# A change to a kernel

A Trainium2 kernel in Tile. Each change is traced through the code before it is run; then its result is given, and at the end why.

## The inputs

From the reference program:

~~~python
D_MODEL = 1024
BATCH = 1
SEQ = 512
DEPTH = 1
SB_HEADS = 8
SB_HEAD_DIM = 64
SB_WIDTH = SB_HEADS * SB_HEAD_DIM
SB_BLOCK = 128
GDN_HEADS = 4
GDN_HEAD_DIM = 128
GDN_WIDTH = GDN_HEADS * GDN_HEAD_DIM
GDN_CHUNK = 64
CONV_K = 4
EPS = 1e-6
SPLIT_SIZES = (3 * SB_WIDTH, SB_WIDTH, 3 * GDN_WIDTH, GDN_WIDTH, GDN_HEADS, GDN_HEADS, D_MODEL, D_MODEL)
N_IN = 3 * SB_WIDTH + SB_WIDTH + 3 * GDN_WIDTH + GDN_WIDTH + 2 * GDN_HEADS + 2 * D_MODEL
DIFF_HEADS = 4
DIFF_HEAD_DIM = 64
DIFF_WIDTH = DIFF_HEADS * 2 * DIFF_HEAD_DIM
FOX_HEADS = 8
FOX_HEAD_DIM = 64
FOX_WIDTH = FOX_HEADS * FOX_HEAD_DIM
MIX_WIDTH = DIFF_WIDTH + FOX_WIDTH
IN_COLS = 3 * DIFF_WIDTH + 3 * FOX_WIDTH + FOX_HEADS
D_FF = 4 * D_MODEL
N_BUCKETS = 32
MAX_DISTANCE = 128
Q_BLOCK = 128
NEG = -1e30
_drawn_inputs = setup_inputs
def setup_inputs(seed=0):
    out = dict(first_inputs(seed))
    for name, value in second_inputs(seed + 1).items():
        if name != "x":
            out[name + "_2"] = value
    return out
def setup_inputs(seed=0):
    import zlib
    import numpy as np
    out = dict(_drawn_inputs(seed))
    spreads = {}
    factors = {'b_f_2': 39.216, 'lam_q1_2': 26.158, 'lam_k1_2': 2.782, 'lam_q2_2': 8.0, 'lam_k2_2': 8.0}
    for name, (base, spread) in spreads.items():
        noise = np.random.default_rng([zlib.crc32(name.encode()), seed]).standard_normal(out[name].shape)
        drawn = base * np.exp(spread * noise) if base else spread * noise
        out[name] = __import__('jax').numpy.asarray(drawn.astype(out[name].dtype))
    for name, factor in factors.items():
        out[name] = (out[name] * factor).astype(out[name].dtype)
    return out
~~~

## The kernel

This version passes the check below. Parts that the changes do not touch are left out, as marked.

~~~python
import math
from contextlib import ExitStack
import concourse.bass as bass
import concourse.tile as tile
from concourse import mybir
from concourse._compat import with_exitstack
F32 = mybir.dt.float32
F32R = mybir.dt.float32r
AF = mybir.ActivationFunctionType
ALU = mybir.AluOpType
P = 128
S = 512
D = 1024
NT = S // P
KD = D // P
EPS = 1e-6
NEG = -1e30
HB = 8
HD = 64
HG = 4
HF = 4
N_BUCKETS = 32
MAX_DISTANCE = 128
LAMBDA_INIT = 0.8 - 0.6 * math.exp(0.0)
GD = 128
class Net:
    def __init__(self, ctx, tc, a, out):
        self.ctx, self.tc, self.nc, self.a, self.out = ctx, tc, tc.nc, a, out
        self.n = 0
        self.banks = {}
    def nm(self, s):
        self.n += 1
        return f"{s}_{self.n}"
    def t(self, pool, shape, dt, tag, bufs=1):
        return pool.tile(list(shape), dt, tag=tag, bufs=bufs, name=self.nm(tag))
    def tmp(self, tag, n=S, dt=F32):
        return self.t(self.tp, [P, n], dt, tag, self.bufs.get(tag, 1))
    def small(self, n, tag="sm", bufs=16):
        return self.t(self.tp, [P, n], F32, tag, bufs)
    def bank(self, tag):
        pool, n = self.banks[tag]
        return self.t(pool, [P, S], F32, tag, n)
    def psum(self, ctx, **banks):
        pool = ctx.enter_context(
            self.tc.tile_pool(name=self.nm("ps"), bufs=1, space=bass.MemoryType.PSUM)
        )
        self.banks.update({tag: (pool, n) for tag, n in banks.items()})
    def consts(self):
        nc, a = self.nc, self.a
        cp = self.cp
        c = lambda n, shape, dt=F32: cp.tile(list(shape), dt, tag=n, name=n)
        self.ones = c("ones", [P, P])
        nc.gpsimd.memset(self.ones, 1.0)
        self.ident = c("ident", [P, P])
        nc.gpsimd.affine_select(
            out=self.ident, in_=self.ones, pattern=[[-1, P]], compare_op=ALU.is_equal,
            fill=0.0, base=0, channel_multiplier=1,
        )
        self.le = c("le", [P, P])
        nc.gpsimd.affine_select(
            out=self.le, in_=self.ones, pattern=[[1, P]], compare_op=ALU.is_ge,
            fill=0.0, base=0, channel_multiplier=-1,
        )
        self.gt = c("gt", [P, P])
        nc.gpsimd.affine_select(
            out=self.gt, in_=self.ones, pattern=[[-1, P]], compare_op=ALU.is_gt,
            fill=0.0, base=0, channel_multiplier=1,
        )
        self.ones_r = c("ones_r", [P, P], F32R)
        nc.vector.tensor_copy(self.ones_r, self.ones)
        self.nones_r = c("nones_r", [P, P], F32R)
        nc.vector.tensor_scalar(self.nones_r, self.ones, -1.0, None, ALU.mult)
        self.ntri_r = c("ntri_r", [P, P], F32R)
        tr = c("tr", [P, P])
        nc.vector.tensor_add(tr, self.gt, self.ident)
        nc.vector.tensor_scalar(self.ntri_r, tr, -1.0, None, ALU.mult)
        self.eps = c("eps", [P, 1])
        nc.gpsimd.memset(self.eps, EPS)
        self.lnqs = c("lnqs", [P, 1])
        nc.gpsimd.memset(self.lnqs, -0.5 * math.log(GD))
        self.pair = {}
        for s in (16, 32):
            m = c(f"pair{s}", [P, P])
            nb = P // (2 * s)
            v = m.rearrange("p (n w) -> p n w", w=2 * s)
            nc.gpsimd.memset(m, 0.0)
            o = self.ones.rearrange("p (n w) -> p n w", w=2 * s)[:, :, s:]
            nc.gpsimd.affine_select(
                out=v[:, :, s:], in_=o, pattern=[[-2 * s, nb], [0, s]],
                compare_op=ALU.is_ge, fill=0.0, base=0, channel_multiplier=1,
            )
            nc.gpsimd.affine_select(
                out=v[:, :, s:], in_=v[:, :, s:], pattern=[[2 * s, nb], [0, s]],
                compare_op=ALU.is_gt, fill=0.0, base=s, channel_multiplier=-1,
            )
            self.pair[s] = m
        self.blk8 = c("blk8", [P, 8])
        nc.vector.tensor_reduce(
            out=self.blk8, in_=self.ident.rearrange("p (g b) -> p b g", b=8),
            axis=mybir.AxisListType.X, op=ALU.add,
        )
    def bcast_row(self, ap, n, tag, bufs=1):
        t = self.t(self.cp, [P, n], F32, tag, bufs)
        self.nc.sync.dma_start(out=t, in_=ap.unsqueeze(0).to_broadcast([P, n]))
        return t
    def load_w(self, src, r0, c0, n=256, extra=None, nk=4):
        nc = self.nc
        ne = extra[1] if extra else 0
        rows = slice(r0, r0 + nk * P)
        raw = self.t(self.wp, [P, nk, n + ne], F32, "raw", 3)
        nc.sync.dma_start(
            out=raw[:, :, :n], in_=src[rows, c0:c0 + n].rearrange("(k p) n -> p k n", p=P)
        )
        if extra:
            nc.sync.dma_start(
                out=raw[:, :, n:],
                in_=src[rows, extra[0]:extra[0] + ne].rearrange("(k p) n -> p k n", p=P),
            )
        hi = self.t(self.wp, [P, nk, n + ne], F32R, "whi", 2)
        lo = self.t(self.wp, [P, nk, n + ne], F32R, "wlo", 2)
        with self.tc.high_priority():
            nc.scalar.copy(hi, raw)
            nc.vector.tensor_sub(lo, raw, hi.bitcast(F32))
        return hi, lo
    def load_cols(self, src, c0, rows=D, n=256, extra=None):
        nk = 1024 // n
        return [self.load_w(src, r0, c0, n, extra, nk) for r0 in range(0, rows, nk * P)]
    def mm3(self, ps, pairs, first=True):
        nc = self.nc
        n = len(pairs)
        for i, (lh, ll, rh, rl) in enumerate(pairs):
            nc.tensor.matmul(ps, lh, rh, start=(first and i == 0), stop=False, skip_group_check=not first)
            nc.tensor.matmul(ps, lh, rl, start=False, stop=False, skip_group_check=not first)
            nc.tensor.matmul(ps, ll, rh, start=False, stop=(i == n - 1), skip_group_check=not first)
    @staticmethod
    def ktiles(w):
        b = 0
        for wh, wl in w:
            yield b, wh, wl
            b += wh.shape[1]
    def proj_b(self, w, j, rhs, n0=0, n1=S, ps=None):
        ps = self.bank("mm") if ps is None else ps
        rh, rl = rhs
        c = slice(j * P, (j + 1) * P)
        self.mm3(ps[:, n0:n1], [
            (wh[:, k, c], wl[:, k, c], rh[:, b + k, n0:n1], rl[:, b + k, n0:n1])
            for b, wh, wl in self.ktiles(w) for k in range(wh.shape[1])
        ])
        return ps
    def proj_a(self, w, t, lhs, n):
        ps = self.bank("mm")
        lh, ll = lhs
        c = slice(t * P, (t + 1) * P)
        self.mm3(ps[:, :n], [
            (lh[:, b + k, c], ll[:, b + k, c], wh[:, k, :n], wl[:, k, :n])
            for b, wh, wl in self.ktiles(w) for k in range(wh.shape[1])
        ])
        return ps
    def split_ps(self, hi, lo, ps, scale=None):
        nc = self.nc
        if scale is None:
            nc.scalar.copy(hi, ps)
            nc.vector.tensor_sub(lo, ps, hi.bitcast(F32))
        else:
            nc.scalar.activation(hi, ps, AF.Copy, scale=scale)
            nc.vector.scalar_tensor_tensor(
                out=lo, in0=ps, scalar=scale, in1=hi.bitcast(F32), op0=ALU.mult, op1=ALU.subtract
            )
    def sigmoid(self, s, x):
        nc = self.nc
        nc.scalar.activation(s, x, AF.Abs)
        nc.scalar.activation(s, s, AF.Exp, scale=-1.0)
        nc.scalar.activation(s, s, AF.Ln, bias=1.0)
        nc.vector.scalar_tensor_tensor(out=s, in0=x, scalar=0.0, in1=s, op0=ALU.min, op1=ALU.subtract)
        nc.scalar.activation(s, s, AF.Exp)
    def silu(self, x, tag):
        s = self.tmp(tag)
        self.sigmoid(s, x)
        self.nc.vector.tensor_mul(x, x, s)
    def rstd(self, ss, n, d):
        nc = self.nc
        l = self.small(n)
        nc.scalar.activation(l, ss, AF.Ln, bias=self.eps, scale=1.0 / d)
        r = self.small(n)
        nc.scalar.activation(r, l, AF.Exp, scale=-0.5)
        return r
    def norm_T(self, x, wb, hT, t, bank="t"):
        nc = self.nc
        h = self.t(self.wp, [P, D], F32, "h", 2)
        ss = self.small(1)
        nc.scalar.activation(h, x, AF.Square, accum_out=ss)
        r = self.rstd(ss, 1, D)
        nc.vector.scalar_tensor_tensor(out=h, in0=x, scalar=r, in1=wb, op0=ALU.mult, op1=ALU.mult)
        for g in range(2):
            ps = self.bank(bank)
            for j in range(4):
                f = (4 * g + j) * P
                nc.tensor.transpose(ps[:, j * P:(j + 1) * P], h[:, f:f + P], self.ident)
            o = (slice(None), slice(4 * g, 4 * g + 4), slice(t * P, (t + 1) * P))
            self.split_ps(hT[0][o], hT[1][o], ps.rearrange("p (k n) -> p k n", k=4))
    def block1(self):
        nc, tc, a = self.nc, self.tc, self.a
        with ExitStack() as ctx:
            lp = ctx.enter_context(tc.tile_pool(name="l1", bufs=1))
            self.lp = lp
            self.tp = ctx.enter_context(tc.tile_pool(name="l1t", bufs=1))
            self.psum(ctx, mm=2, o=1)
            self.bufs = {"g": 4, "l": 2, "av": 2, "ah": 2, "al": 2, "gsb": 2, "sgt": 1}
            wb = self.bcast_row(a["pre_norm_w"][0], D, "nw")
            self.new_hT()
            with ExitStack() as c2:
                self.psum(c2, t=5)
                for t in range(NT):
                    self.norm_T(self.x[:, t], wb, self.hT, t)
                self.g_proj()
                self.g_chain()
            self.sgd = self.t(self.dp, [2, KD // 2, P, 2, S], F32, "sgd")
            self.merges(range(3))
            with ExitStack() as c2:
                self.psum(c2, z=5)
                self.sb()
            self.tail1()
    def g_proj(self):
        nc, a, lp = self.nc, self.a, self.lp
        w_in = a["w_in"][0]
        hT = self.hT
        cw = self.t(lp, [48, P], F32, "cw")
        nc.scalar.dma_start(out=cw, in_=a["conv_w"][0].rearrange("i (c p) -> (i c) p", p=P))
        self.taps = self.t(lp, [P, 48], F32, "taps")
        ps = self.bank("t")
        nc.tensor.transpose(ps[:, :48], cw, self.ident[:48, :48])
        nc.vector.tensor_copy(self.taps, ps[:, :48])
        al = self.bcast_row(a["a_log"][0], HG, "al")
        dt = self.bcast_row(a["dt_bias"][0], HG, "dt")
        self.gnw = self.bcast_row(a["gdn_norm_w"][0], GD, "gnw")
        self.gate = self.t(lp, [P, NT, S], F32, "s8")
        ab = self.t(lp, [P, NT, 8], F32, "ab")
        for u in range(2):
            w = self.load_cols(w_in, 3584 + 256 * u, extra=(4096, 8) if u == 0 else None)
            n = 264 if u == 0 else 256
            for t in range(NT):
                ps = self.proj_a(w, t, hT, n)
                nc.scalar.copy(self.gate[:, t, u * 256:(u + 1) * 256], ps[:, :256])
                if u == 0:
                    nc.vector.tensor_copy(ab[:, t, :], ps[:, 256:264])
        for c in range(NT):
            self.silu(self.gate[:, c], "g")
            gw = self.gate[:, c].rearrange("p (h d) -> p h d", h=HG)
            nc.gpsimd.tensor_tensor(
                out=gw, in0=gw, in1=self.gnw.unsqueeze(1).to_broadcast([P, HG, GD]), op=ALU.mult
            )
        N = NT * HG
        v3 = lambda t: t.rearrange("p (c h) -> p c h", h=HG)
        bc = lambda t: t.unsqueeze(1).to_broadcast([P, NT, HG])
        nea = self.small(HG)
        nc.scalar.activation(nea, al, AF.Exp)
        az = self.small(2 * N, "az", 2)
        z = az.rearrange("p (w c h) -> p w c h", w=2, h=HG)
        nc.vector.tensor_tensor(out=z[:, 0], in0=ab[:, :, 0:4], in1=bc(dt), op=ALU.add)
        nc.vector.tensor_scalar(z[:, 1], ab[:, :, 4:8], -1.0, None, ALU.mult)
        l = self.small(2 * N, "az", 2)
        nc.vector.scalar_tensor_tensor(out=l, in0=az, scalar=-1.0, in1=az, op0=ALU.mult, op1=ALU.min)
# ... lines 263 to 271 left out
        self.kq = self.t(self.big, [P, HG, 2, S], F32, "xr")
        self.vT = self.t(lp, [P, HG, S], F32, "s1")
        dst = {
            "k": (2560, 4, lambda h: self.kq[:, h, 0, :]),
# ... lines 276 to 318 left out
    def g_chain(self):
        nc, tc, a, lp = self.nc, self.tc, self.a, self.lp
        N = NT * HG
# ... lines 322 to 324 left out
        ps = self.bank("t")
# ... lines 326 to 343 left out
        M = self.t(lp, [P, NT, HG, P], F32, "s1")
# ... lines 345 to 390 left out
        B = 16
        mb = self.t(lp, [P, B, B], F32, "mb")
        md_ap = md
        src = bass.AP(tensor=md_ap.tensor, offset=md_ap.offset, ap=[[B * P + B, P], [P, B], [1, B]])
        nc.sync.dma_start(out=mb, in_=src)
        X = self.t(lp, [P, B, B], F32, "X")
# ... lines 397 to 419 left out
        E = self.t(lp, [P, NT, HG, P], F32, "s7")
# ... lines 421 to 444 left out
        H = P // 2
# ... lines 446 to 512 left out
        for c in range(NT):
# ... lines 514 to 519 left out
            self.split_ps(self.oT[0][:, :, ck], self.oT[1][:, :, ck], v4(ps))
    def qk_tile(self, pool, tag, bufs, w_in, cq, ck):
        qk = self.t(pool, [P, 4, S], F32R, tag, bufs)
        for i, (c0, scale) in enumerate(((ck, None), (cq, HD ** -0.5))):
            w = self.load_cols(w_in, c0, n=P)
            ps = self.proj_b(w, 0, self.hT)
            b = 2 * (1 - i)
            self.split_ps(qk[:, b], qk[:, b + 1], ps, scale)
        return qk
    def sb(self):
        nc, a, lp = self.nc, self.a, self.lp
        w_in = a["w_in"][0]
        hT = self.hT
        v = self.t(self.big, [P, 2, NT, S], F32R, "xr")
        for u in range(2):
            w = self.load_cols(w_in, 1024 + 256 * u)
            for t in range(NT):
                ps = self.proj_a(w, t, hT, 256)
                c = slice(u * 256, (u + 1) * 256)
                self.split_ps(v[:, 0, t, c], v[:, 1, t, c], ps[:, :256])
        self.osb = (self.t(lp, [P, HG, S], F32R, "s5"), self.t(lp, [P, HG, S], F32R, "s8"))
        def prep(p):
            qk = self.qk_tile(lp, f"s{3 + p % 2}", 1, w_in, P * p, 512 + P * p)
            w = self.load_cols(w_in, 1536 + P * p, n=P)
            ps = self.proj_b(w, 0, hT)
            g = self.tmp("gsb")
            self.sigmoid(g, ps)
            nc.vector.tensor_mul(g, g, ps)
            return qk, g
        pairs = [prep(0), prep(1)]
        for p in range(HG):
            for e in range(2):
                self.sb_head(p, e, *pairs[p], v)
            if p + 2 < HG:
                pairs.append(prep(p + 2))
            if p == 1:
                self.merges(range(3, 4))
    SBG = (((3, 0, 256), (2, 256, 256)), ((1, 0, 384),), ((0, 0, 512),))
    def sb_head(self, p, e, qk, gate, v):
        nc, lp = self.nc, self.lp
        pe = slice(e * HD, (e + 1) * HD)
# ... lines 561 to 590 left out
        ps = self.bank("o")
        order = (2, 1, 0)
        nmm = 0
        for gi in order:
# ... lines 595 to 609 left out
            for kb, o, w in grp:
# ... lines 611 to 614 left out
                )
            hi = self.tmp("ah", n, F32R)
            lo = self.tmp("al", n, F32R)
            nc.gpsimd.tensor_scalar(hi, av[:, :n], 1.0, 0.0, ALU.mult, ALU.add)
            nc.vector.tensor_sub(lo, av[:, :n], hi.bitcast(F32))
            vc = slice(p * P, (p + 1) * P)
            for kb, o, w in grp:
                for vi, part in ((0, hi), (0, lo), (1, hi)):
                    nmm += 1
                    nc.tensor.matmul(
# ... lines 625 to 630 left out
        nc.vector.tensor_sub(self.osb[1][pe, p], o, self.osb[0][pe, p].bitcast(F32))
    def merges(self, units):
        nc, a = self.nc, self.a
        w_in = a["w_in"][0]
        for u in units:
            for which, c0 in enumerate((4104, 5128)):
                w = self.load_cols(w_in, c0 + 256 * u)
                for j in range(2):
                    ps = self.proj_b(w, j, self.hT)
                    s = self.tmp("sgt")
                    self.sigmoid(s, ps)
                    nc.sync.dma_start(out=self.sgd[which, u, :, j], in_=s)
    def tail1(self):
        nc, a, lp = self.nc, self.a, self.lp
        mg = [(self.t(lp, [P, 4, S], F32R, f"s{i}"), self.t(lp, [P, 4, S], F32R, f"s{j}")) for i, j in ((2, 3), (4, 6))]
        for u in range(4):
            prod = []
            for which, (wb, oT) in enumerate((("w_branch_sb", self.osb), ("w_branch_gdn", self.oT))):
                sg = self.t(self.wp, [P, 2, S], F32, "h", 2)
                nc.sync.dma_start(out=sg, in_=self.sgd[which, u])
                wm = self.load_cols(a[wb][0], 256 * u, rows=512)
                for j in range(2):
                    ps = self.proj_b(wm, j, oT)
                    nc.vector.tensor_mul(sg[:, j], sg[:, j], ps)
                prod.append(sg)
            for j in range(2):
                k = 2 * u + j
                m = prod[0][:, j]
                nc.vector.tensor_add(m, m, prod[1][:, j])
                hi, lo = mg[k // 4][0][:, k % 4], mg[k // 4][1][:, k % 4]
                nc.scalar.copy(hi, m)
                nc.vector.tensor_sub(lo, m, hi.bitcast(F32))
        self.x = self.t(self.big, [P, NT, D], F32, "xr")
        for t in range(NT):
            nc.sync.dma_start(out=self.x[:, t], in_=a["x"][0, t * P:(t + 1) * P, :])
        pw = self.bcast_row(a["post_norm_w"][0], D, "nw")
        self.out_proj(
            a["w_out"][0],
            lambda k, t: (mg[k // 4][0][:, k % 4, t * P:(t + 1) * P], mg[k // 4][1][:, k % 4, t * P:(t + 1) * P]),
            pw, (("s5", 1), ("s8", 1)), "l",
        )
    def out_proj(self, w, lhs, pw, ytags, sqtag):
        nc = self.nc
        yt = [self.t(self.lp, [P, 2, D], F32, tag, bufs) for tag, bufs in ytags]
        y = lambda t: yt[t // 2][:, t % 2]
        ss = self.small(NT * 4, "ss", 2)
        for u in range(4):
            wu = self.load_cols(w, 256 * u)
            for t in range(NT):
                ps = self.bank("mm")
                self.mm3(ps[:, :256], [
                    (*lhs(k, t), wu[k // 4][0][:, k % 4], wu[k // 4][1][:, k % 4]) for k in range(KD)
                ])
                sq = self.tmp(sqtag, 256)
                i = t * 4 + u
                nc.scalar.activation(sq, ps[:, :256], AF.Square, accum_out=ss[:, i:i + 1])
                c = slice(256 * u, 256 * (u + 1))
                nc.vector.tensor_mul(y(t)[:, c], ps[:, :256], pw[:, c])
        for t in range(NT):
            s1 = self.small(1)
            nc.vector.tensor_reduce(out=s1, in_=ss[:, 4 * t:4 * t + 4], axis=mybir.AxisListType.X, op=ALU.add)
            r = self.rstd(s1, 1, D)
            x = self.x[:, t]
            nc.vector.scalar_tensor_tensor(out=x, in0=y(t), scalar=r, in1=x, op0=ALU.mult, op1=ALU.add)
    def block2(self):
        nc, tc, a = self.nc, self.tc, self.a
        with ExitStack() as ctx:
            self.lp = ctx.enter_context(tc.tile_pool(name="l2", bufs=1))
            self.tp = ctx.enter_context(tc.tile_pool(name="l2t", bufs=1))
            self.psum(ctx, mm=2, z=2, t=2, o=2)
            self.bufs = {"s": 6}
            wb = self.bcast_row(a["ln_attn_pre_2"][0], D, "nw")
            self.new_hT()
            for t in range(NT):
                self.norm_T(self.x[:, t], wb, self.hT, t)
            self.tables2()
            self.attn2()
    def new_hT(self):
        self.hT = (self.t(self.big, [P, KD, S], F32R, "hTh"), self.t(self.big, [P, KD, S], F32R, "hTl"))
    def tables2(self):
        nc, a, lp = self.nc, self.a, self.lp
        lv = self.tmp("s", 4 * HD)
        lq = lv.rearrange("p (w v d) -> p w v d", w=2, v=2)
        for v, names in enumerate((("lam_q1_2", "lam_q2_2"), ("lam_k1_2", "lam_k2_2"))):
            for w, name in enumerate(names):
                nc.sync.dma_start(out=lq[:, w, v], in_=a[name][0].unsqueeze(0).to_broadcast([P, HD]))
        pr = self.tmp("s", 2 * HD)
        pv = pr.rearrange("p (w d) -> p w d", w=2)
        nc.vector.tensor_mul(pv, lq[:, :, 0], lq[:, :, 1])
        le = self.small(2)
        nc.vector.tensor_reduce(out=le, in_=pv, axis=mybir.AxisListType.X, op=ALU.add)
        nc.scalar.activation(le, le, AF.Exp)
        self.nlam = self.t(lp, [P, 1], F32, "nlam")
        nc.vector.tensor_scalar(self.nlam, le[:, 0:1], -1.0, -LAMBDA_INIT, ALU.mult, ALU.add)
        nc.vector.tensor_add(self.nlam, self.nlam, le[:, 1:2])
        self.sg = self.t(lp, [P, 1], F32, "sg")
        nc.sync.dma_start(out=self.sg, in_=a["subln_g_2"][0].unsqueeze(1))
        nc.vector.tensor_scalar(self.sg, self.sg, 1.0 - LAMBDA_INIT, None, ALU.mult)
        self.mean_r = self.t(lp, [P, P], F32R, "mean_r")
        nc.vector.tensor_scalar(self.mean_r, self.ones, 1.0 / (2 * HD), None, ALU.mult)
        NB = N_BUCKETS
        rb = self.t(lp, [NB + 1, HF], F32, "rb")
        nc.sync.dma_start(out=rb[:NB], in_=a["rel_bias_2"])
        nc.gpsimd.memset(rb[NB:], NEG)
        rw = self.t(self.tp, [NB + 1, HF, P], F32, "s", 6)
        nc.vector.tensor_copy(rw, rb.unsqueeze(2).to_broadcast([NB + 1, HF, P]))
        W = S + P
        oh = self.t(self.wp, [NB + 1, W], F32, "h", 2)
        nc.sync.dma_start(out=oh, in_=a["onehot"])
        self.bias = self.t(lp, [P, HF, S], F32, "bias")
        for h in range(HF):
            r = self.t(self.wp, [P, W], F32, "h", 2)
            for c0, c1 in ((0, S), (S, W)):
                ps = self.bank("t")
                nc.tensor.matmul(ps[:, :c1 - c0], rw[:, h], oh[:, c0:c1], start=True, stop=True)
                nc.scalar.copy(r[:, c0:c1], ps[:, :c1 - c0])
            rd = self.t(self.dp, [P, W], F32, f"rd{h}")
            nc.sync.dma_start(out=rd, in_=r)
            nc.sync.dma_start(
                out=self.bias[:, h],
                in_=bass.AP(tensor=rd.tensor, offset=rd.offset + P - 1, ap=[[W - 1, P], [1, S]]),
            )
    def attn2(self):
        nc, a, lp = self.nc, self.a, self.lp
        w_in = a["w_in_2"][0]
        hT = self.hT
        def values(c0, extra=None):
            v = self.t(lp, [P, 2, NT, S], F32R, "v", 2)
            ex = None
            if extra:
                ex = self.t(lp, [P, NT, extra[1]], F32, "fl")
            for u in range(2):
                w = self.load_cols(w_in, c0 + 256 * u, extra=extra if u == 0 else None)
                n = 256 + (extra[1] if extra and u == 0 else 0)
                for t in range(NT):
                    ps = self.proj_a(w, t, hT, n)
                    c = slice(u * 256, (u + 1) * 256)
                    self.split_ps(v[:, 0, t, c], v[:, 1, t, c], ps[:, :256])
                    if n > 256:
                        nc.vector.tensor_copy(ex[:, t], ps[:, 256:n])
            return v, ex
        self.aT = []
        for hf in range(2):
            t = self.t(lp, [P, 2, 2 * hf + 2, 2 * P], F32R, f"aT{hf}")
            z = self.tmp("s", P)
            nc.gpsimd.memset(z, 0.0)
            for w in range(2):
                nc.vector.tensor_copy(t[:, w, 2 * hf + 1, 0:P], z)
            self.aT.append(t)
        mixd = self.t(lp, [P, 2, HF, S], F32R, "mixd")
        dv, _ = values(2 * S)
        qk = lambda c0, p: self.qk_tile(lp, "qk", 3, w_in, c0 + P * p, c0 + S + P * p)
        tiles = [qk(0, 0), qk(0, 1), qk(0, 2)]
        done = None
        for h in range(HF):
            po = self.diff_head(h, tiles[h], dv)
            if done:
                self.diff_norm(*done, mixd)
            done = (h, po)
            if h == 0:
                tiles.append(qk(0, 3))
            if h == 1:
                fv, fl = values(5 * S, extra=(6 * S, 2 * HF))
            if h == 2:
                tiles = tiles[:4] + [qk(3 * S, 0)]
                self.fox_cum(fl)
            if h == 3:
                tiles.append(qk(3 * S, 1))
                self.diff_norm(*done, mixd)
        mixf = self.t(lp, [P, 2, HF, S], F32R, "v", 2)
        for p in range(HF):
            for e in range(2):
                self.fox_head(p, e, tiles[4 + p], fv, mixf)
            if p + 2 < HF:
                tiles.append(qk(3 * S, p + 2))
        pw = self.bcast_row(a["ln_attn_post_2"][0], D, "nw")
        mix = lambda k: (mixd if k < 4 else mixf)
        self.out_proj(
            a["w_out_2"][0],
            lambda k, t: tuple(mix(k)[:, w, k % 4, t * P:(t + 1) * P] for w in range(2)),
            pw, (("qk", 3), ("qk", 3)), "s",
        )
    def scores(self, qk, pe, i):
        ps = self.bank("z")
        n = max(2 * P, (i + 1) * P)
        qc = slice(i * P, (i + 1) * P)
        self.mm3(ps[:, :n], [(qk[pe, 0, qc], qk[pe, 1, qc], qk[pe, 2, :n], qk[pe, 3, :n])])
        return ps
    def softmax(self, ps, bias, n, s1):
        nc = self.nc
        s = self.tmp("s")
        m = self.small(1)
        nc.vector.tensor_tensor_reduce(
            s[:, :n], ps[:, :n], bias, -1.0, 3.0e38, ALU.add, ALU.min, m
        )
        nc.scalar.activation(s[:, :n], s[:, :n], AF.Exp, bias=m, scale=-1.0, accum_out=s1)
        return s
    def transposed(self, p, i):
        nc = self.nc
        ps = self.bank("t")
        for kb in range(i + 1):
            c = slice(kb * P, (kb + 1) * P)
            nc.tensor.transpose(ps[:, c], p[:, c], self.ident)
        a = self.aT[i // 2]
        c = slice((i % 2) * P, (i % 2 + 1) * P)
        n = (i + 1) * P
        self.split_ps(a[:, 0, :i + 1, c], a[:, 1, :i + 1, c], ps[:, :n].rearrange("p (k q) -> p k q", q=P))
    def weighted(self, po, v, vc, hf):
        nc = self.nc
        a = self.aT[hf]
        nk = 2 * hf + 2
        for kb in range(nk):
            for x, (vi, ai) in enumerate(((0, 0), (0, 1), (1, 0))):
                nc.tensor.matmul(
                    po[:, 2 * P * hf:2 * P * (hf + 1)], v[:, vi, kb, vc], a[:, ai, kb],
                    start=(hf == 0 and kb == 0 and x == 0), stop=(kb == nk - 1 and x == 2),
                    skip_group_check=True,
                )
    def diff_head(self, h, qk, dv):
        nc = self.nc
        po = None
        for i in range(NT):
            n = (i + 1) * P
            sums = self.small(2)
            p = []
            for w in range(2):
                ps = self.scores(qk, slice(w * HD, (w + 1) * HD), i)
                p.append(self.softmax(ps, self.bias[:, h, S - n:], n, sums[:, w:w + 1]))
            r = self.small(2)
            nc.vector.reciprocal(r, sums)
            nc.vector.tensor_scalar(r[:, 1:2], r[:, 1:2], self.nlam, None, ALU.mult)
            nc.vector.tensor_scalar(p[1][:, :n], p[1][:, :n], r[:, 1:2], None, ALU.mult)
            nc.vector.scalar_tensor_tensor(
# ... lines 864 to 876 left out
        sq = r
# ... lines 878 to 880 left out
        hi, lo = t[:, 0], t[:, 1]
        nc.scalar.copy(hi, sq)
        nc.vector.tensor_sub(lo, sq, hi.bitcast(F32))
        ps = self.bank("o")
        nc.tensor.matmul(ps, self.mean_r, hi, start=True, stop=False)
        nc.tensor.matmul(ps, self.mean_r, lo, start=False, stop=True)
        nc.scalar.activation(r, ps, AF.Ln, bias=self.eps)
# ... lines 888 to 891 left out
    def fox_cum(self, fl):
        nc, a, lp = self.nc, self.a, self.lp
        F = 2 * HF
        N = NT * F
# ... lines 896 to 904 left out
        ps = self.bank("t")
# ... lines 906 to 915 left out
        ps = self.bank("t")
        for c in range(NT):
            nc.tensor.transpose(ps[:F, c * P:(c + 1) * P], self.cum[:, c], self.ident)
        row = self.t(self.tp, [F, S], F32, "s", 6)
        nc.scalar.activation(row, ps[:F], AF.Copy, scale=-1.0)
        self.rowd = self.t(self.dp, [F, S], F32, "rowd")
        nc.sync.dma_start(out=self.rowd, in_=row)
    def fox_head(self, pr, e, qk, fv, mixf):
        nc = self.nc
        pe = slice(e * HD, (e + 1) * HD)
        h = 2 * pr + e
        nck = self.t(self.wp, [P, S], F32, "h", 2)
        nc.sync.dma_start(out=nck, in_=self.rowd[h].unsqueeze(0).to_broadcast([P, S]))
        po = None
        fbs = self.t(self.lp, [P, NT, S], F32, "bias")
        for i in range(NT):
            n = (i + 1) * P
            fb = fbs[:, i]
            nc.scalar.activation(fb[:, :n], nck[:, :n], AF.Identity, bias=self.cum[:, i, h:h + 1])
            d = fb[:, n - P:n]
            nc.gpsimd.affine_select(
                out=d, in_=d, pattern=[[-1, P]], compare_op=ALU.is_ge, fill=NEG, base=0, channel_multiplier=1
            )
            ps = self.scores(qk, pe, i)
            s1 = self.small(1)
            p = self.softmax(ps, fb[:, :n], n, s1)
            r = self.small(1)
            nc.vector.reciprocal(r, s1)
            nc.vector.tensor_scalar(p[:, :n], p[:, :n], r, None, ALU.mult)
            self.transposed(p, i)
            if i % 2:
                if po is None:
                    po = self.bank("o")
                self.weighted(po, fv, slice(pr * P, (pr + 1) * P), i // 2)
        self.split_ps(mixf[pe, 0, pr], mixf[pe, 1, pr], po[pe, :])
    def mlp(self):
        nc, tc, a = self.nc, self.tc, self.a
        w_up, w_down = a["w_up_2"][0], a["w_down_2"][0]
        KF = w_up.shape[1] // P
        with ExitStack() as ctx:
            lp = ctx.enter_context(tc.tile_pool(name="l3", bufs=1))
            self.lp = self.tp = lp
            self.psum(ctx, mm=4, o=4)
            self.bufs = {"s": 4, "uh": 5, "ul": 5}
            wb = self.bcast_row(a["ln_mlp_pre_2"][0], D, "nw")
            pw = self.bcast_row(a["ln_mlp_post_2"][0], D, "nw")
            self.new_hT()
            for t in range(NT):
                self.norm_T(self.x[:, t], wb, self.hT, t, "o")
            us = []
            for u in range(KF // 2):
                w = self.load_cols(w_up, 256 * u)
                bank = [None, None]
                if u == 0:
                    for n0 in (0, S // 2):
                        for j in range(2):
                            bank[j] = self.proj_b(w, j, self.hT, n0, n0 + S // 2, bank[j])
                for j in range(2):
                    ps = bank[j] if u == 0 else self.proj_b(w, j, self.hT)
                    ut = self.t(lp, [P, S], F32, f"u{2 * u + j}")
                    nc.scalar.activation(ut, ps, AF.Relu)
                    nc.vector.tensor_mul(ut, ut, ps)
                    us.append(ut)
            y0 = self.t(lp, [P, NT, S], F32, "y0")
            ss = self.small(2 * NT, "ss", 2)
            H = D // 2
            for half in range(2):
                acc = [self.bank(b) for b in (("o",) * 4 if half == 0 else ("mm",) * 4)]
                hc = slice(half * H, (half + 1) * H)
                last = KF - 4 if half else KF
                pend = []
                for k2 in range(0, KF, 2):
                    wh, wl = self.load_w(w_down, k2 * P, half * H, n=H, nk=2)
                    for k in (k2, k2 + 1):
                        uh = self.tmp("uh", dt=F32R)
                        ul = self.tmp("ul", dt=F32R)
                        nc.scalar.copy(uh, us[k])
                        nc.vector.tensor_sub(ul, us[k], uh.bitcast(F32))
                        step = (k, uh, ul, wh[:, k - k2], wl[:, k - k2])
                        if k < last:
                            for t in range(NT):
                                self.down(acc[t], step, t, KF)
                        else:
                            pend.append(step)
                for t in range(NT):
                    for step in pend:
                        self.down(acc[t], step, t, KF)
                    sq = self.tmp("s")
                    nc.scalar.activation(sq, acc[t], AF.Square, accum_out=ss[:, 2 * t + half:2 * t + half + 1])
                    y = y0[:, t] if half == 0 else self.tmp("s")
                    nc.vector.tensor_mul(y, acc[t], pw[:, hc])
                    if half == 0:
                        continue
                    s1 = self.small(1)
                    nc.vector.tensor_add(s1, ss[:, 2 * t:2 * t + 1], ss[:, 2 * t + 1:2 * t + 2])
                    r = self.rstd(s1, 1, D)
                    for v, c in ((y0[:, t], slice(0, H)), (y, hc)):
                        nc.vector.scalar_tensor_tensor(
                            out=v, in0=v, scalar=r, in1=self.x[:, t, c], op0=ALU.mult, op1=ALU.add
                        )
                        nc.sync.dma_start(out=self.out[0, t * P:(t + 1) * P, c], in_=v)
    def down(self, acc, step, t, KF):
        nc = self.nc
        k, uh, ul, wh, wl = step
        c = slice(t * P, (t + 1) * P)
        nc.tensor.matmul(acc, uh[:, c], wh, start=(k == 0), stop=False)
        nc.tensor.matmul(acc, uh[:, c], wl, start=False, stop=False)
        nc.tensor.matmul(acc, ul[:, c], wh, start=False, stop=(k == KF - 1))
    def build(self, upto=2):
        tc, ctx, nc, a = self.tc, self.ctx, self.nc, self.a
        self.cp = ctx.enter_context(tc.tile_pool(name="const", bufs=1))
        self.wp = ctx.enter_context(tc.tile_pool(name="w", bufs=1))
        self.big = ctx.enter_context(tc.tile_pool(name="big", bufs=1))
        self.tp = self.wp
        self.dp = ctx.enter_context(tc.tile_pool(name="dram", bufs=1, space=bass.MemoryType.DRAM))
        nc.scalar.preload_act_table_set("natural_log_exp_and_others")
        x = self.t(self.big, [P, NT, D], F32, "xr")
        for t in range(NT):
            nc.sync.dma_start(out=x[:, t], in_=a["x"][0, t * P:(t + 1) * P, :])
        self.consts()
        self.x = x
        self.block1()
        if upto == 1:
            for t in range(NT):
                nc.sync.dma_start(out=self.out[0, t * P:(t + 1) * P, :], in_=self.x[:, t])
            return
        self.block2()
        self.mlp()
def onehot():
    import numpy as np
    W = S + P
    d = S - 1 - np.arange(W)
    half = N_BUCKETS // 2
    large = half + np.floor(
        np.log(np.maximum(d, 1) / half) / math.log(MAX_DISTANCE / half) * (N_BUCKETS - half) + 1e-9
    )
    b = np.where(d < half, d, np.minimum(large, N_BUCKETS - 1)).astype(np.int64)
    b = np.where(d < 0, N_BUCKETS, b)
    m = np.zeros((N_BUCKETS + 1, W), np.float32)
    m[b, np.arange(W)] = 1.0
    return m
@with_exitstack
def kernel_body(ctx: ExitStack, tc: tile.TileContext, ins: dict, out: bass.AP):
    Net(ctx, tc, ins, out).build()
_INS = [
    "x", "pre_norm_w", "post_norm_w", "w_in", "conv_w", "a_log", "dt_bias", "gdn_norm_w", "w_branch_sb",
    "w_branch_gdn", "w_out", "ln_attn_pre_2", "w_in_2", "b_f_2", "lam_q1_2", "lam_k1_2", "lam_q2_2", "lam_k2_2",
    "subln_g_2", "rel_bias_2", "w_out_2", "ln_attn_post_2", "ln_mlp_pre_2", "w_up_2", "w_down_2", "ln_mlp_post_2",
]
def kernel(**inputs):
# ... lines 1066 to 1075 left out
    for name, a in arrays.items():
        aps[name] = nc.dram_tensor(f"in_{name}_dram", a.shape, _mybir.dt.from_np(a.dtype), kind="ExternalInput").ap()
    shape = arrays["x"].shape
    out = nc.dram_tensor("out_0_dram", shape, _mybir.dt.float32, kind="ExternalOutput").ap()
    with _tile.TileContext(nc) as tc:
        kernel_body(tc, aps, out)
    r = _run(nc, [{f"in_{n}_dram": a for n, a in arrays.items()}], core_ids=[0])
    return r.results[0]["out_0_dram"]
~~~

## The check

Each version is built for the chip and then run in the instruction-level simulator with its race detector on. The run must end, and the outputs must be finite and agree with the reference within bounds. A version can fail by a data race, a semaphore race, a deadlock, NaN or inf, wrong values, a read of memory that it has not written, or a refusal by the build. The simulator fills memory that was never written with NaN and refuses most reads of bytes that still belong to an earlier tile. Tile gives a tile its slot at its first write; tiles of one tag take their slots in the order in which the code first writes them, while other ready work may be reordered; a deadlock over slots is found when the kernel is built.

## Change 1, to the kernel above

~~~diff
--- before.py
+++ after.py
@@ -36,7 +36,7 @@
     def tmp(self, tag, n=S, dt=F32):
         return self.t(self.tp, [P, n], dt, tag, self.bufs.get(tag, 1))
     def small(self, n, tag="sm", bufs=16):
-        return self.t(self.tp, [P, n], F32, tag, bufs)
+        return self.t(self.wp, [P, n], F32, tag, bufs)
     def bank(self, tag):
         pool, n = self.banks[tag]
         return self.t(pool, [P, S], F32, tag, n)
@@ -101,9 +101,11 @@
         )
     def bcast_row(self, ap, n, tag, bufs=1):
         t = self.t(self.cp, [P, n], F32, tag, bufs)
-        self.nc.sync.dma_start(out=t, in_=ap.unsqueeze(0).to_broadcast([P, n]))
+        return self.fill_row(t, ap)
+    def fill_row(self, t, ap):
+        self.nc.sync.dma_start(out=t, in_=ap.unsqueeze(0).to_broadcast([P, t.shape[-1]]))
         return t
-    def load_w(self, src, r0, c0, n=256, extra=None, nk=4):
+    def load_w(self, src, r0, c0, n=256, extra=None, nk=4, dst=None):
         nc = self.nc
         ne = extra[1] if extra else 0
         rows = slice(r0, r0 + nk * P)
@@ -116,8 +118,7 @@
                 out=raw[:, :, n:],
                 in_=src[rows, extra[0]:extra[0] + ne].rearrange("(k p) n -> p k n", p=P),
             )
-        hi = self.t(self.wp, [P, nk, n + ne], F32R, "whi", 2)
-        lo = self.t(self.wp, [P, nk, n + ne], F32R, "wlo", 2)
+        hi, lo = dst or [self.t(self.wp, [P, nk, n + ne], F32R, tag, 2) for tag in ("whi", "wlo")]
         with self.tc.high_priority():
             nc.scalar.copy(hi, raw)
             nc.vector.tensor_sub(lo, raw, hi.bitcast(F32))
@@ -198,18 +199,17 @@
                 nc.tensor.transpose(ps[:, j * P:(j + 1) * P], h[:, f:f + P], self.ident)
             o = (slice(None), slice(4 * g, 4 * g + 4), slice(t * P, (t + 1) * P))
             self.split_ps(hT[0][o], hT[1][o], ps.rearrange("p (k n) -> p k n", k=4))
-    def block1(self):
+    def block1(self, c_ps):
         nc, tc, a = self.nc, self.tc, self.a
         with ExitStack() as ctx:
             lp = ctx.enter_context(tc.tile_pool(name="l1", bufs=1))
             self.lp = lp
             self.tp = ctx.enter_context(tc.tile_pool(name="l1t", bufs=1))
-            self.psum(ctx, mm=2, o=1)
             self.bufs = {"g": 4, "l": 2, "av": 2, "ah": 2, "al": 2, "gsb": 2, "sgt": 1}
-            wb = self.bcast_row(a["pre_norm_w"][0], D, "nw")
+            wb = self.nw
             self.new_hT()
             with ExitStack() as c2:
-                self.psum(c2, t=5)
+                self.psum(c2, t=5, o=1)
                 for t in range(NT):
                     self.norm_T(self.x[:, t], wb, self.hT, t)
                 self.g_proj()
@@ -217,8 +217,9 @@
             self.sgd = self.t(self.dp, [2, KD // 2, P, 2, S], F32, "sgd")
             self.merges(range(3))
             with ExitStack() as c2:
-                self.psum(c2, z=5)
+                self.psum(c2, z=5, o=1)
                 self.sb()
+            self.psum(c_ps, z=2, t=2, o=2)
             self.tail1()
     def g_proj(self):
         nc, a, lp = self.nc, self.a, self.lp
@@ -663,48 +664,56 @@
         self.x = self.t(self.big, [P, NT, D], F32, "xr")
         for t in range(NT):
             nc.sync.dma_start(out=self.x[:, t], in_=a["x"][0, t * P:(t + 1) * P, :])
-        pw = self.bcast_row(a["post_norm_w"][0], D, "nw")
+        pw = [self.fill_row(self.tmp("g"), a["post_norm_w"][0, i * S:(i + 1) * S]) for i in range(2)]
         self.out_proj(
             a["w_out"][0],
             lambda k, t: (mg[k // 4][0][:, k % 4, t * P:(t + 1) * P], mg[k // 4][1][:, k % 4, t * P:(t + 1) * P]),
             pw, (("s5", 1), ("s8", 1)), "l",
-        )
-    def out_proj(self, w, lhs, pw, ytags, sqtag):
+            [self.t(lp, [P, KD, 256], F32R, tag) for tag in ("s1", "s7")], a["ln_attn_pre_2"][0],
+        )
+    def out_proj(self, w, lhs, pw, ytags, sqtag, wlast, wnext):
         nc = self.nc
         yt = [self.t(self.lp, [P, 2, D], F32, tag, bufs) for tag, bufs in ytags]
         y = lambda t: yt[t // 2][:, t % 2]
         ss = self.small(NT * 4, "ss", 2)
-        for u in range(4):
-            wu = self.load_cols(w, 256 * u)
+        wb = self.bcast_row(wnext, D, "nw")
+        units = [self.load_cols(w, 256 * u) for u in range(3)]
+        for i in range(2):
+            self.load_w(w, i * S, 768, dst=[t[:, 4 * i:4 * i + 4] for t in wlast])
+        units.append([wlast])
+        def one(u, t):
+            ps = self.bank("mm")
+            self.mm3(ps[:, :256], [
+                (*lhs(b + k, t), wh[:, k], wl[:, k])
+                for b, wh, wl in self.ktiles(units[u]) for k in range(wh.shape[1])
+            ])
+            sq = self.tmp(sqtag, 256)
+            i = t * 4 + u
+            nc.scalar.activation(sq, ps[:, :256], AF.Square, accum_out=ss[:, i:i + 1])
+            c = slice(256 * u, 256 * (u + 1))
+            cp = slice(256 * (u % 2), 256 * (u % 2 + 1))
+            nc.vector.tensor_mul(y(t)[:, c], ps[:, :256], pw[u // 2][:, cp])
+        for u in range(2):
             for t in range(NT):
-                ps = self.bank("mm")
-                self.mm3(ps[:, :256], [
-                    (*lhs(k, t), wu[k // 4][0][:, k % 4], wu[k // 4][1][:, k % 4]) for k in range(KD)
-                ])
-                sq = self.tmp(sqtag, 256)
-                i = t * 4 + u
-                nc.scalar.activation(sq, ps[:, :256], AF.Square, accum_out=ss[:, i:i + 1])
-                c = slice(256 * u, 256 * (u + 1))
-                nc.vector.tensor_mul(y(t)[:, c], ps[:, :256], pw[:, c])
+                one(u, t)
+        self.new_hT()
         for t in range(NT):
+            one(2, t)
+            one(3, t)
             s1 = self.small(1)
             nc.vector.tensor_reduce(out=s1, in_=ss[:, 4 * t:4 * t + 4], axis=mybir.AxisListType.X, op=ALU.add)
             r = self.rstd(s1, 1, D)
             x = self.x[:, t]
             nc.vector.scalar_tensor_tensor(out=x, in0=y(t), scalar=r, in1=x, op0=ALU.mult, op1=ALU.add)
-    def block2(self):
+            self.norm_T(x, wb, self.hT, t)
+    def block2(self, c_ps):
         nc, tc, a = self.nc, self.tc, self.a
         with ExitStack() as ctx:
             self.lp = ctx.enter_context(tc.tile_pool(name="l2", bufs=1))
             self.tp = ctx.enter_context(tc.tile_pool(name="l2t", bufs=1))
-            self.psum(ctx, mm=2, z=2, t=2, o=2)
             self.bufs = {"s": 6}
-            wb = self.bcast_row(a["ln_attn_pre_2"][0], D, "nw")
-            self.new_hT()
-            for t in range(NT):
-                self.norm_T(self.x[:, t], wb, self.hT, t)
             self.tables2()
-            self.attn2()
+            self.attn2(c_ps)
     def new_hT(self):
         self.hT = (self.t(self.big, [P, KD, S], F32R, "hTh"), self.t(self.big, [P, KD, S], F32R, "hTl"))
     def tables2(self):
@@ -750,7 +759,7 @@
                 out=self.bias[:, h],
                 in_=bass.AP(tensor=rd.tensor, offset=rd.offset + P - 1, ap=[[W - 1, P], [1, S]]),
             )
-    def attn2(self):
+    def attn2(self, c_ps):
         nc, a, lp = self.nc, self.a, self.lp
         w_in = a["w_in_2"][0]
         hT = self.hT
@@ -803,12 +812,17 @@
                 self.fox_head(p, e, tiles[4 + p], fv, mixf)
             if p + 2 < HF:
                 tiles.append(qk(3 * S, p + 2))
-        pw = self.bcast_row(a["ln_attn_post_2"][0], D, "nw")
+        self.c2.close()
+        self.psum(c_ps, m2=2, o=4)
+        self.banks["t"] = self.banks["o"]
+        pw = self.t(lp, [P, 2, S], F32, "pw")
+        self.fill_row(pw.rearrange("p a b -> p (a b)"), a["ln_attn_post_2"][0])
         mix = lambda k: (mixd if k < 4 else mixf)
+        wl = self.t(lp, [P, 2, KD, 256], F32R, "v", 2)
         self.out_proj(
             a["w_out_2"][0],
             lambda k, t: tuple(mix(k)[:, w, k % 4, t * P:(t + 1) * P] for w in range(2)),
-            pw, (("qk", 3), ("qk", 3)), "s",
+            [pw[:, 0], pw[:, 1]], (("qk", 3), ("qk", 3)), "s", [wl[:, 0], wl[:, 1]], a["ln_mlp_pre_2"][0],
         )
     def scores(self, qk, pe, i):
         ps = self.bank("z")
@@ -955,23 +969,20 @@
         with ExitStack() as ctx:
             lp = ctx.enter_context(tc.tile_pool(name="l3", bufs=1))
             self.lp = self.tp = lp
-            self.psum(ctx, mm=4, o=4)
             self.bufs = {"s": 4, "uh": 5, "ul": 5}
-            wb = self.bcast_row(a["ln_mlp_pre_2"][0], D, "nw")
             pw = self.bcast_row(a["ln_mlp_post_2"][0], D, "nw")
-            self.new_hT()
-            for t in range(NT):
-                self.norm_T(self.x[:, t], wb, self.hT, t, "o")
             us = []
             for u in range(KF // 2):
                 w = self.load_cols(w_up, 256 * u)
-                bank = [None, None]
+                bank = [self.bank(("mm", "m2")[u % 2]) for _ in range(2)]
                 if u == 0:
                     for n0 in (0, S // 2):
                         for j in range(2):
-                            bank[j] = self.proj_b(w, j, self.hT, n0, n0 + S // 2, bank[j])
+                            self.proj_b(w, j, self.hT, n0, n0 + S // 2, bank[j])
                 for j in range(2):
-                    ps = bank[j] if u == 0 else self.proj_b(w, j, self.hT)
+                    ps = bank[j]
+                    if u:
+                        self.proj_b(w, j, self.hT, ps=ps)
                     ut = self.t(lp, [P, S], F32, f"u{2 * u + j}")
                     nc.scalar.activation(ut, ps, AF.Relu)
                     nc.vector.tensor_mul(ut, ut, ps)
@@ -980,7 +991,7 @@
             ss = self.small(2 * NT, "ss", 2)
             H = D // 2
             for half in range(2):
-                acc = [self.bank(b) for b in (("o",) * 4 if half == 0 else ("mm",) * 4)]
+                acc = [self.bank(b) for b in (("o",) * 4 if half == 0 else ("mm", "mm", "m2", "m2"))]
                 hc = slice(half * H, (half + 1) * H)
                 last = KF - 4 if half else KF
                 pend = []
@@ -1032,14 +1043,19 @@
         x = self.t(self.big, [P, NT, D], F32, "xr")
         for t in range(NT):
             nc.sync.dma_start(out=x[:, t], in_=a["x"][0, t * P:(t + 1) * P, :])
+            if t == 0:
+                self.nw = self.bcast_row(a["pre_norm_w"][0], D, "nw")
         self.consts()
         self.x = x
-        self.block1()
+        self.psum(ctx, mm=2)
+        self.c2 = ExitStack()
+        c3 = ctx.enter_context(ExitStack())
+        self.block1(self.c2)
         if upto == 1:
             for t in range(NT):
                 nc.sync.dma_start(out=self.out[0, t * P:(t + 1) * P, :], in_=self.x[:, t])
             return
-        self.block2()
+        self.block2(c3)
         self.mlp()
 def onehot():
     import numpy as np
~~~

### Trace

1. The diff, hunk by hunk.
 - `small` allocates in `self.wp` instead of `self.tp`.
 - `fill_row` is split out of `bcast_row`, with the row length taken from the tile.
 - `load_w` gains `dst`, a pair of destinations replacing whi/wlo.
 - `block1(c_ps)`: mm moves out to `build`, o joins the t and z scopes, and z=2, t=2, o=2 open on `c_ps` before `tail1`.
 - `tail1`: pw is two half rows under tag g; the last weights go to s1 and s7.
 - `out_proj`: nw is loaded early, three units are loaded up front, `new_hT` and `norm_T` are called inside.
 - `block2` loses its psum call and its norm loop.
 - `attn2` closes `self.c2`, opens m2=2, o=4, aliases `self.banks["t"]`, and uses a pw tile and a third "v" tile.
 - `mlp` takes mm, m2 and o from the outer scopes.
 - `build` loads nw after the first x tile and opens mm=2.

2. `small` in `wp`. `wp` is open from `build` to the end, so every call finds it. One tag, 16 slots, now shared across phases. `ss` has two slots: block 1's out_proj, block 2's out_proj, then the mlp; each earlier tile is dead when the third is first written. Closed by `ss = self.small(2 * NT, "ss", 2)` being the third allocation, after the last read of the first.

3. `fill_row`. For nw, `t.shape[-1]` is 1024 and the source row is 1024 long. In `tail1` each `self.tmp("g")` is [P,512], and the source slice `i * S:(i + 1) * S` is 512 long. In `attn2` the rearranged pw has last dim 1024. In `one`, u=0 uses pw[0][:, 0:256], u=1 pw[0][:, 256:512], u=2 pw[1][:, 0:256], u=3 pw[1][:, 256:512]. Columns 256u are matched each time. Closed.

4. `wlast` shapes. For i=0 `dst` is t[:, 0:4], for i=1 t[:, 4:8]; raw is [P,4,256], and column base 768 is that of unit 3. `units.append([wlast])` yields one (wh, wl) pair with shape[1]=8 in `ktiles`, so k runs 0 to 7. The lhs callback gets b+k, 0 to 7 for all units. In `tail1` s1 and s7 held 8192-byte tiles ([P,4,4,128]) and the new ones are 8x256x4 = 8192. In `attn2` wl is 2x8x256x4 = 16384, the size of a "v" slot; dv and fv take the two slots, mixf takes dv's, wl takes fv's. fv's last reader is in `fox_head`, before. Closed.

5. Can the preloaded units deadlock? whi and wlo have two slots; unit 0 fills both, so unit 1's copies need unit 0's matmuls finished. Those matmuls need mm banks, which ACT's Square and DVE's mul drain, and both are traced after the loads. A copy without a slot is not ready, and ready work of the ACT and DVE queues may go ahead. Tiles of whi still come in code order 0, 1, 2, and wlast's raw follows unit 2's. `one(2, 0)` needs unit 2, which needs only units 0 and 1 consumed. No cycle is printed.

6. hT and nw slots. `new_hT` reuses hTh and hTl, bufs 1. First write is `split_ps` in `norm_T` for t=0; in block 1 the old readers (g_proj, merges, sb) are all traced earlier, in block 2 the last `qk` projection is. `nw` in `out_proj` waits for the earlier row's readers, the norm loop at the start. Closed. `norm_T(x, wb, self.hT, t)` reads x after the in-place update of `self.x[:, t]`, on a tracked tile. Closed.

7. PSUM in block 1. mm=2 from `build`, plus t=5, o=1: 8 banks. After that scope closes, mm=2, z=5, o=1: 8. After `sb`, mm=2 with z=2, t=2, o=2: 8. `tail1` takes mm for `proj_b` and "t" in `norm_T`, from the new pool. `block2` uses mm, z, t, o from it. All exactly 8, the chip's count of 2 KiB banks per partition, as the Trainium skill's PSUM page states.

8. PSUM after `self.c2.close()`. The 6-bank pool ends. `self.psum(c_ps, m2=2, o=4)` opens one pool on c3 with m2 and o meant to hold 6 banks, beside mm=2. Then `self.banks["t"] = self.banks["o"]`. Which tag do the transposes get? `norm_T` is called without a bank, so `bank="t"`. In `bank`: `pool, n = self.banks[tag]` gives (the new pool, 4), and `return self.t(pool, [P, S], F32, tag, n)` passes the argument tag, still the string "t", on to `pool.tile(..., tag=tag, bufs=bufs, ...)`. Only pool and count are aliased; the tag is not.

9. Does that pool really carry all three tags? Block 2's `out_proj` makes 4x2 = 8 tiles of tag "t" there, bufs 4. `mlp` makes four of tag "o", bufs 4, through `("o",) * 4 if half == 0`. `mlp` also makes tag "m2", bufs 2, for odd u and for half 1. Without `offset=`, slots are shared within one tag only, so the pool needs 4 + 4 + 2 = 10 banks, 20 KiB per partition. With mm=2 the demand is 12 banks, 24 KiB, against 16 KiB. Before the change `norm_T(..., "o")` used tag "o" itself, and mm=4, o=4 made exactly 8.

10. Could t and o overlay each other because t's tiles die first? Distinct tags without `offset=`, as here, own distinct slots within an open pool, and nothing closes the pool between `out_proj` and `mlp`. The pool on its own exceeds the whole PSUM, so neither the closing of c2 nor the order of pools helps.

11. SBUF in block 2, in bytes per partition. l2: bias 8192, aT 4096+8192, mixd 16384, v 32768, qk 24576, mean_r 512, fl 128, nlam/sg/rb about 96, pw 4096: 99040. l2t: 6x2048 = 12288. w: h 8192, raw 12672, whi and wlo 16896: 37760. big: 49152. const: ten 512-byte squares, nw 4096, gnw 512, smalls about 160: 9888. Sum 208128 of about 212,800 (about 208 KiB), leaving about 4,700 for sm, az, ss, cum and others. fox_cum and diff_norm are partly left out, so the total cannot be finished; it is tight but not shown to overflow.

12. `mlp` banks. bank takes mm, mm for u=0 and m2, m2 for u=1; half 1 takes mm, mm, m2, m2. For u=0 both halves of each bank are written by `proj_b` with start on each half: j=0 n0=0, j=1 n0=0, then the n0=256 groups, each finished before its bank's next start. The second start clears bits but not data, as the Trainium skill's PSUM page states. Closed.

13. Weighing. Shapes, indices, SBUF slot order and block 1's banks close. The one certain fault is step 8: tag "t" adds four banks to a pool meant for six, which is met when the kernel is built, before any execution. The forecast is a refusal for lack of PSUM space.

Verdict before the run: the build refuses it (chance of passing: 5 in 100).

### Result

The version was refused by the build.

~~~text
ValueError: Not enough space for pool "ps_1372" with 20 kb per partition, max_allocated=0 in MemoryType.PSUM. There was 6 banks left
  Pool allocated at kernel.py:44
  line 1097, in kernel: kernel_body(tc, aps, out)
~~~

## Trying a fix

Steps 8 and 9 found it: pool "ps_1372" asks 20 kb, the ten banks of tags t, o and m2, while mm leaves 6 of eight. The alias must carry the tag too, so a repair stores it in the entry that `bank` reads.

~~~diff
--- before.py
+++ after.py
@@ -39,5 +39,5 @@
         return self.t(self.wp, [P, n], F32, tag, bufs)
     def bank(self, tag):
-        pool, n = self.banks[tag]
+        pool, n, tag = self.banks[tag]
         return self.t(pool, [P, S], F32, tag, n)
     def psum(self, ctx, **banks):
@@ -45,5 +45,5 @@
             self.tc.tile_pool(name=self.nm("ps"), bufs=1, space=bass.MemoryType.PSUM)
         )
-        self.banks.update({tag: (pool, n) for tag, n in banks.items()})
+        self.banks.update({tag: (pool, n, tag) for tag, n in banks.items()})
     def consts(self):
         nc, a = self.nc, self.a
~~~

The aliased entry now yields tag "o", so the last pool needs 4 + 2 banks and, with mm=2, exactly eight. Its eight transpose tiles rotate through four slots and are dead before the accumulators of `mlp` need them. Other entries keep their own tags. The risks left are the tight SBUF total in block 2, a slot deadlock around the preloaded units, and a left-out line that unpacks `self.banks`; none of them is shown by the printed code. Chance of passing: 77 in 100.

The patched version passed the check.

The run confirms the cause and the cure: the build accepts the pool and the check passes, though the patched version was not run on a chip. Both edits belong together, since the entry that one writes is the entry that the other unpacks. The patch gives up no part of the change: sharing the "o" slots is what the alias was for. The feared left-out line was a guess, and the pass also shows no slot deadlock or SBUF overflow.

## Why change 1 failed

Slots of a pool are shared within one tag, by the tag string that `pool.tile` receives; that is Tile's rule, and the bank count is that of the Trainium skill's PSUM page. Before the change each key of `self.banks` was also the tag of its pool, and the mlp's `norm_T` was handed "o" outright.

On a chip. The build refuses this version, so no program exists and nothing reaches a chip.

The trace in hindsight. The forecast of the trace was right, and the cause too; steps 8 and 9 decided it.

Three steps hold a slip that does not touch the verdict. Step 1 calls the new tile of `attn2` "a third "v" tile", but it is the fourth: `dv`, `fv` and `mixf` come before `wl`, as step 4 lists them. Step 6 names the norm loop at the start as the earlier readers of `nw`, which holds only for block 1's `out_proj`; in block 2 they are the `norm_T` calls inside block 1's `out_proj`. Step 7 says that `block2` uses mm from the pool opened before `tail1`, but that pool holds only z, t and o, and mm stays in the pool of `build`; the total of eight banks stands.

The numbers of step 11 add up as written. Step 11 left its total open because of left-out lines, and step 5 rested on reordering; the pass of the patched version settles both doubts for this build.

To carry over. When a change aliases one PSUM tag to another through a lookup table, check which tag string finally reaches `pool.tile`, and add up the banks of every tag the pool then serves.
